# A change to a kernel

A Trainium2 kernel in raw Bass. Each change is traced through the code before it is run; then its result is given, and at the end why.

## The inputs

From the reference program:

~~~python
D_MODEL = 1024
BATCH = 1
SEQ = 1024
DEPTH = 2
CHUNK = 64
N_META = 16
N_A_LAYERS = DEPTH // 2
N_B_LAYERS = DEPTH - N_A_LAYERS
GDN_HEADS = 8
GDN_HEAD_DIM = 128
GDN_WIDTH = GDN_HEADS * GDN_HEAD_DIM
CONV_WIDTH = 4
SB_HEADS = 16
SB_HEAD_DIM = 64
SB_WIDTH = SB_HEADS * SB_HEAD_DIM
SB_BLOCK = 128
D_FF = -(-(8 * D_MODEL) // (3 * 256)) * 256
GDN_IN_COLS = 4 * GDN_WIDTH + 2 * GDN_HEADS
EPS = 1e-6
kernel_name = "yoco_gdn_stickbreaking_hybrid"
_drawn_inputs = setup_inputs
def setup_inputs(seed: int = 0) -> dict:
    key = jax.random.key(seed)
    ks = jax.random.split(key, 20)
    f32 = jnp.float32
    dense = lambda k, shape, fan_in: jax.random.normal(k, shape, f32) * (fan_in ** -0.5)
    gain = lambda k, shape: 1.0 + 0.02 * jax.random.normal(k, shape, f32)
    dt = jnp.exp(jax.random.uniform(ks[5], (N_A_LAYERS, GDN_HEADS), f32, math.log(1e-3), math.log(1e-1)))
    return {
        "x": jax.random.normal(ks[0], (BATCH, SEQ, D_MODEL), f32),
        "meta_tokens": jax.random.normal(ks[1], (N_META, D_MODEL), f32),
        "gdn_norm_g": gain(ks[2], (N_A_LAYERS, D_MODEL)),
        "gdn_w_in": dense(ks[3], (N_A_LAYERS, D_MODEL, GDN_IN_COLS), D_MODEL),
        "gdn_conv_w": dense(ks[4], (N_A_LAYERS, CONV_WIDTH, 3 * GDN_WIDTH), CONV_WIDTH),
        "gdn_a_log": jnp.log(jax.random.uniform(ks[6], (N_A_LAYERS, GDN_HEADS), f32, 1.0, 16.0)),
        "gdn_dt_bias": dt + jnp.log(-jnp.expm1(-dt)),
        "gdn_onorm_g": gain(ks[7], (N_A_LAYERS, GDN_HEAD_DIM)),
        "gdn_w_out": dense(ks[8], (N_A_LAYERS, GDN_WIDTH, D_MODEL), GDN_WIDTH),
        "kv_norm_g": gain(ks[9], (D_MODEL,)),
        "w_kv": dense(ks[10], (D_MODEL, 2 * SB_WIDTH), D_MODEL),
        "sb_norm_g": gain(ks[11], (N_B_LAYERS, D_MODEL)),
        "sb_w_q": dense(ks[12], (N_B_LAYERS, D_MODEL, SB_WIDTH), D_MODEL),
        "sb_w_o": dense(ks[13], (N_B_LAYERS, SB_WIDTH, D_MODEL), SB_WIDTH),
        "ffn_norm_g": gain(ks[14], (DEPTH, D_MODEL)),
        "ffn_w_gate_up": dense(ks[15], (DEPTH, D_MODEL, 2 * D_FF), D_MODEL),
        "ffn_w_down": dense(ks[16], (DEPTH, D_FF, D_MODEL), D_FF),
        "final_norm_g": gain(ks[17], (D_MODEL,)),
    }
def setup_inputs(seed=0):
    import zlib
    import numpy as np
    out = dict(_drawn_inputs(seed))
    spreads = {}
    factors = {'gdn_onorm_g': 4.438,
     'kv_norm_g': 5.395,
     'sb_norm_g': 8.0,
     'ffn_norm_g': 3.021,
     'final_norm_g': 2.872}
    for name, (base, spread) in spreads.items():
        noise = np.random.default_rng([zlib.crc32(name.encode()), seed]).standard_normal(out[name].shape)
        drawn = base * np.exp(spread * noise) if base else spread * noise
        out[name] = __import__('jax').numpy.asarray(drawn.astype(out[name].dtype))
    for name, factor in factors.items():
        out[name] = (out[name] * factor).astype(out[name].dtype)
    return out
~~~

## The kernel

This version passes the check below. Parts that the changes do not touch are left out, as marked.

~~~python
import concourse.bass as bass
from concourse import mybir
from contextlib import ExitStack
F32 = mybir.dt.float32
F32R = mybir.dt.float32r
BF16 = mybir.dt.bfloat16
ALU = mybir.AluOpType
ACT = mybir.ActivationFunctionType
D = 1024
KT = D // 128
SEQ = 1024
META = 16
# ... lines 13 to 17 left out
NC = L // C
# ... lines 19 to 21 left out
BELOW = [(2, 4, 26, 2), (4, 8, 13, 4), (8, 16, 6, 8), (16, 32, 3, 16), (32, 40, 2, 32)]
# ... lines 23 to 44 left out
P_KV = Phase(16, 4, ALL_CH, P_GO)
P_Q = Phase(8, 4, SEQ_CH, P_KV)
# ... lines 47 to 54 left out
CONSTS = 3 + sum(3 if w > 1 << v else 1 for v in range(LEVELS) for _, _, w in level_blocks(1 << v))
UNITS = [(h, i) for big in (7, 6, 5, 4) for h in range(2) for i in (big, 7 - big)]
NU = len(UNITS)
TURNS = [[(0, 1)], [(0, 2)], [(0, 3)], [(0, 3), (3, 1)], [(0, 4), (4, 1)], [(0, 4), (4, 2)], [(0, 4), (4, 3)],
         [(0, 3), (3, 3), (6, 2)]]
V_PARTS = [(0, 4), (4, 4), (8, 1)]
# ... lines 61 to 82 left out
X_OF = [0, 4, 1, 2, 5, 3, 6]
GP = 2 * FG
DOWN_K = [(0, 4), (4, 4), (8, 3)]
NP = GP + 4 * len(DOWN_K)
RING = (4, 5)
STEPS = [(p, i) for i in (0, 2, 6, 1, 3, 4, 5) for p in range(2)] + [(p, i) for p in range(2, GP) for i in range(7)]
for _p in range(GP, NP, 4):
    STEPS += [(p, i) for i in range(5) for p in (_p, _p + 1)] + [(p, i) for p in (_p, _p + 1) for i in (6, 5)]
    STEPS += [(p, i) for p in (_p + 2, _p + 3) for i in range(7)]
STEP_NO = {s: n for n, s in enumerate(STEPS)}
RAW_DONE = [max(STEP_NO[p, i] for i in range(7) if i != 5) for p in range(NP)]
# ... lines 94 to 105 left out
READ_OUT = [max([a + 1 for a, v in enumerate(ADDS) if STEP_NO[v[:2]] <= n], default=0) for n in range(len(STEPS))]
COMPLETE = {(p, b): max(a + 1 for a, v in enumerate(ADDS) if v[0] == p and v[2] == b) for p in range(NP) for b in BLOCKS}
COMPLETE_STEP = {(p, b): max(STEP_NO[v[:2]] for v in ADDS if v[0] == p and v[2] == b) for p in range(NP) for b in BLOCKS}
# ... lines 109 to 113 left out
for _p in [p for p in range(NP) if p % 2 or p >= GP]:
# ... lines 115 to 118 left out
for _p in range(2, NP):
    _n = STEP_NO[_p, 0]
# ... lines 121 to 124 left out
SUM_NO = {s: n for n, s in enumerate([(0, 5), (0, 3), (1, 5), (1, 3), (0, 1), (1, 1), (0, 6), (1, 6)]
# ... lines 126 to 136 left out
def second_tiles(m, l):
    if m.layer:
# ... lines 139 to 141 left out
REFILL_AT = {STEP_NO[GP + 4 * c, 0] + (-3, -1, 1, 2, 4, 5, 7)[o]: (c, i) for c in range(len(DOWN_K)) for o, i in enumerate(REFILL_ORDER)}
def trunk(nc, x, meta_tokens, gdn_norm_g, gdn_w_in, gdn_conv_w, gdn_a_log, gdn_dt_bias, gdn_onorm_g,
# ... lines 144 to 154 left out
    s_in_w = s_in.rearrange("c p (t j) -> t p c j", t=32)
    w_in = gdn_w_in[0].rearrange("(k p) n -> p k n", p=128)
    w_go = gdn_w_out[0].rearrange("(k p) n -> p k n", p=128)
    w_kvv = w_kv.rearrange("(k p) n -> p k n", p=128)
    w_q = sb_w_q[0].rearrange("(k p) n -> p k n", p=128)
    w_o = sb_w_o[0].rearrange("(k p) n -> p k n", p=128)
    w_gu = [ffn_w_gate_up[i].rearrange("(k p) n -> p k n", p=128) for i in range(2)]
    w_dn = [ffn_w_down[i].rearrange("(t p) n -> t p n", p=128) for i in range(2)]
    w_dk = [ffn_w_down[i].rearrange("(t p) n -> p t n", p=128) for i in range(2)]
    ctx = ExitStack()
    with ctx:
        def sem(name):
            return ctx.enter_context(nc.semaphore(name))
        def keep(name, shape, dt=F32):
            return ctx.enter_context(nc.sbuf_tensor(name, shape, dt))
        hT = keep("hT", [128, KT, L])
        ident = keep("ident", [128, 128])
        ones = keep("ones", [128, 128])
        pvec = keep("pvec", [128, 121 + 24])
        epsc = keep("epsc", [128, 4])
        CONV, GN, ON, KVN, SBN, FN, FIN = 0, 96, 104, 105, 113, 121, 137
        class Mill:
            def __init__(self, layer):
                self.layer, self.ring = layer, RING[layer]
                self.halves = 2 - layer
                self.hn = (L, SEQ)[layer] // 2
                self.t00 = (0, META)[layer]
                self.before = (P_GO, P_O)[layer]
                self.QP, self.QF, self.RAW, self.TS, self.RH, self.RL = ([None] * 7 for _ in range(6))
            def weight_block(self, p, i):
                kn, raw = tiles_of(p), self.RAW[p % 2]
                half, col = {0: (0, 0), 1: (0, 0), 2: (1, 0), 6: (1, 0), 3: (0, 128), 4: (1, 128), 5: (0, 0)}[i]
                if i == 5:
# ... lines 188 to 194 stand in the diff
                return self.QL3[:, k:k + kn, :] if q == 3 else self.QP[q][:, k:k + kn, 1, :]
            def q_full(self, q, k, kn):
                return self.QX3[:, k:k + kn, :] if q == 3 else self.QF[q][:, k:k + kn, 1, :]
            def out_block(self, p, b):
                return (self.ua if p % 2 else self.sg)[:, b[0], b[1], :]
            def parts(self, t):
                return t if self.halves == 1 else t.rearrange("p (s n) -> p s n", s=2)
            def acc(self, n):
                if self.halves == 1:
                    return PS[:, (n + 6) % 8, 0:self.hn]
                s = 2 * ((n + (5 if n >= 4 else 3)) % 4)
                return PS[:, s:s + 2, 0:self.hn // 2]
            def total(self, h):
                return PS[:, 4 + h, 0:self.hn] if self.halves == 1 else PS[:, 6 - 6 * h:8 - 6 * h, 0:self.hn // 2]
            def half_stream(self, t, h):
                t0 = self.t00 + self.hn * h
                return hT[:, t, t0:t0 + self.hn]
            def factor(self, h):
                return self.rs[h]
            def gain_of(self, t):
                return pvec[:, FN + 8 * self.layer + t:FN + 8 * self.layer + t + 1]
            def ready(self, l, ch=None):
                if self.layer:
                    return TAKEN0[P_O] + 2 * l + (2 if ch is None else ch + 1)
                return TAKEN0[P_GO] + max(GO_ORDER.index((l, c)) for c in range(3)) + 1
        mills = [Mill(0), Mill(1)]
        for m in mills:
            with ExitStack() as a:
                def ff(name, shape, dt=F32):
                    return a.enter_context(nc.sbuf_tensor(f"{name}_{m.layer}", shape, dt))
                def operand(q):
                    with ExitStack() as b:
                        m.QP[q] = b.enter_context(nc.sbuf_tensor(f"QP{q}_{m.layer}", [128, 4, 2, m.hn], F32R))
                    with ExitStack() as b:
                        m.QF[q] = b.enter_context(nc.sbuf_tensor(f"QF{q}_{m.layer}", [128, 4, 2, m.hn], F32))
                    ff(f"q_space{q}", [128, 8 * m.hn])
                if m.layer:
# ... lines 232 to 238 left out
                if m.layer:
                    ff("ua_pad", [128, 256])
                m.QH3 = ff("QH3", [128, 4, m.hn], F32R)
                with ExitStack() as b:
                    m.QL3 = b.enter_context(nc.sbuf_tensor(f"QL3_{m.layer}", [128, 4, m.hn], F32R))
                m.QX3 = ff("QX3", [128, 4, m.hn])
                if m.layer:
# ... lines 246 to 251 left out
                for s in range(2):
                    m.RAW[s] = ff(f"RAW{s}", [128, KT, 256])
# ... lines 254 to 258 left out
                if m.layer:
# ... lines 260 to 270 left out
        with ExitStack() as a:
            a.enter_context(nc.sbuf_tensor("y_pad", [128, 19168], F32))
            YB = a.enter_context(nc.sbuf_tensor("YB", [128, 2, 2, L], F32R))
            kraw, kWL, kWH = [None] * 4, [None] * 4, [None] * 4
            def kv_slot(s):
                with ExitStack() as b:
                    kraw[s] = b.enter_context(nc.sbuf_tensor(f"kraw{s}", [128, D], F32))
                kWL[s] = a.enter_context(nc.sbuf_tensor(f"kWL{s}", [128, D], F32R))
                kWH[s] = a.enter_context(nc.sbuf_tensor(f"kWH{s}", [128, D], F32R))
            kv_slot(0)
            kv_slot(1)
            a.enter_context(nc.sbuf_tensor("k_pad", [128, 64], F32))
# ... lines 283 to 289 left out
        with ExitStack() as a:
            def over_x(name, shape, dt=F32):
                return a.enter_context(nc.sbuf_tensor(name, shape, dt))
# ... lines 293 to 297 left out
            with ExitStack() as b:
                b.enter_context(nc.sbuf_tensor("xpad", [128, KT, L], F32))
# ... lines 300 to 302 left out
                lastH = b.enter_context(nc.sbuf_tensor("lastH", [128, D], F32R))
                b.enter_context(nc.sbuf_tensor("cin_pad", [128, L + 3 - D], F32))
# ... lines 305 to 308 left out
                lastL = b.enter_context(nc.sbuf_tensor("lastL", [128, D], F32R))
                b.enter_context(nc.sbuf_tensor("abT_pad", [128, L - D], F32))
# ... lines 311 to 315 left out
            with ExitStack() as b:
                raw45 = [b.enter_context(nc.sbuf_tensor(f"raw{s}", [128, D], F32)) for s in (4, 5)]
# ... lines 318 to 323 left out
            with ExitStack() as b:
                b.enter_context(nc.sbuf_tensor("sqb_pad", [128, 64], F32))
                sqb = b.enter_context(nc.sbuf_tensor("sqb", [128, 2, KT, 348], F32))
        with ExitStack() as a:
            def att_x(name, shape, dt=F32):
                return a.enter_context(nc.sbuf_tensor(name, shape, dt))
# ... lines 330 to 339 left out
        with ExitStack() as a:
            def head_only(name, shape):
                return a.enter_context(nc.sbuf_tensor(name, shape, F32))
# ... lines 343 to 356 left out
        with ExitStack() as a:
            def gdn_const(name, shape, dt=F32):
                return a.enter_context(nc.sbuf_tensor(name, shape, dt))
# ... lines 360 to 371 left out
        with ExitStack() as a:
            def att(name, shape, dt=F32):
                return a.enter_context(nc.sbuf_tensor(name, shape, dt))
# ... lines 375 to 395 left out
        with ExitStack() as a:
            def core(name, shape, dt=F32):
                return a.enter_context(nc.sbuf_tensor(name, shape, dt))
            def pair(name, shape):
                return [core(f"{name}_{g}", shape) for g in range(2)]
            dec = [core("dec_0", [C, GW]), dec_1]
            NT, Kde, V, U, attn, Qd, Kd = ([None, None] for _ in range(7))
# ... lines 403 to 427 left out
        with ExitStack() as a:
            raw = [a.enter_context(nc.sbuf_tensor(f"raw{s}", [128, D], F32)) for s in range(4)] + raw45
        WL = [keep(f"WL{s}", [128, D], F32R) for s in range(4)] + WL45
        WH = [keep(f"WH{s}", [128, D], F32R) for s in range(4)] + WH45
        raw, WL, WH = raw + kraw, WL + kWL, WH + kWH
        raw, WL, WH = raw + raw[3:4], WL + [lastL], WH + [lastH]
# ... lines 434 to 449 left out
        ob = sem("ob")
        stored = [sem("stored0"), sem("stored1")]
        o_out = [sem(f"o_out{i}") for i in range(4)]
        block = ctx.enter_context(nc.Block())
        SQ0 = {P_GO: 0, P_KV: 24, P_O: 27}
        ACC0 = {P_GO: 0, P_KV: 21, P_O: 30}
        R0 = {P_GO: 0, P_KV: 2, P_O: 5}
        SQ_END, R_END = 43, 7
        Y0 = {"x": 0, P_KV: 9}
        cs = {}
        for n in ("ss kk tr x xu ft ks up op sp oss rn eg dec vt xc mh ml uf oc orn dm kn nt att u kd r us snew on "
                  "sq m0 lt qk sm2").split():
            cs[n] = [sem(f"c_{n}{g}") for g in range(2)]
        dm0, lt0 = sem("dm0"), sem("lt0")
        c_load, c_loadv, c_gb, c_gs, c_gate, c_s0, x_hi, x_lo, x_lp = (sem(n) for n in (
            "c_load", "c_loadv", "c_gb", "c_gs", "c_gate", "c_s0", "x_hi", "x_lo", "x_lp"))
        def by_head(t):
            return t.rearrange("p (h j) -> p h j", h=HG)
        def lower(t, v):
            first, step, count, width = BELOW[v]
            lead = max(0, first + width - step)
            return t[..., lead:lead + step * count].rearrange(("p (m w) -> p m w" if len(t.shape) == 2 else "p h (m w) -> p h m w"),
                                                              w=step)[..., first - lead:first - lead + width]
        def upper(t, v):
            b, count = 2 << v, BELOW[v][2]
            if v == 4:
                return t[..., 0:96].rearrange(("p (m w) -> p m w" if len(t.shape) == 2 else "p h (m w) -> p h m w"), w=32)[..., 0:3:2, :]
            return t[..., 0:2 * b * count].rearrange(("p (m w) -> p m w" if len(t.shape) == 2 else "p h (m w) -> p h m w"),
                                                     w=2 * b)[..., 0:b]
        def split(t, v):
            return t.rearrange(("p (m w) -> p m w" if len(t.shape) == 2 else "p h (m w) -> p h m w"), w=BELOW[v][3])
        def since(ended, n):
            return ended[0], ended[1] + n
# ... lines 483 to 494 stand in the diff
                return [(ss_r, R0[P_O] + 2)] if m.layer and p == 0 and b[1] else []
            if p <= GP + 1:
                g = p // 2
                if p % 2 == 0:
                    return [since(m.f_a, 4 * (g - 1) + n + 1) if n in (1, 3) else since(m.st_c, 16 * g)]
                return [since({0: m.st_a, 1: m.st_d, 2: m.st_b, 3: m.st_d}[n], 16 * g)]
            return [since(m.f_h, INTO_NO[p - 2, n] + 1)]
        def step_done(p, i):
            return STEP_NO[p, i] + 1
        t_load = [sem("t_load0"), sem("t_load1")]
        (t_vload, t_hi, t_lo, t_zero, t_z, t_kp, t_km, t_p, t_tr, t_ca, t_pv, t_ot, t_oh, t_ol) = (
            sem(f"t_{n}") for n in "vload hi lo zero z kp km p tr ca pv ot oh ol".split())
        PSf = PS[:, :, :].rearrange("p b n -> p (b n)")
        def keys_of(j):
            return (KL0, KH0, QS0) if j == 0 else (set_o if j % 2 else set_e)
        PARTS = [2] * 8 + [1] * 8 + [2] * 8
        def stored_by(l):
            return 16 * (16 + sum(PARTS[l % 2:l + 1:2]))
        def dvT_of(j):
            return dvT1 if j else dvT0
        def dV_of(j):
            return dV12[j % 2] if j else dV0
        def P_of(U):
            return (PB, Psm)[U % 2][U // 2 % 2]
        def PT_of(U):
            return (PTb, PTs)[U % 2][U // 2 % 2]
        def tail_of(U):
            return 512 if U % 2 else 1024
        def q_bank(m, ch):
            return 5 - ch if m % 2 else 6 + ch
        def weights_of(ph, j):
            w = {P_GO: w_go, P_KV: w_kvv, P_Q: w_q, P_O: w_o}[ph]
            return w[:, :, ds(j * 128, 128)]
        def slot3(t):
            return t[:, :].rearrange("p (k n) -> p k n", k=KT)
        TILES = [(0, META, 8)] + [(META + 128 * t, 128, t) for t in range(8)]
# ... lines 531 to 545 left out
        def _(sp):
            def in_weight(j):
                h, s = IN_JOBS[j]
                sp.dma_start(slot3(raw[j % 4]), w_in[:, :, h * 128 + s * D:h * 128 + s * D + 128]).then_inc(raw_in[j % 4], 16)
# ... lines 550 to 577 left out
                if t == 0:
                    for b in range(2):
                        sp.wait_ge(stored[b], 16 * 16)
                else:
                    for g in range(2):
                        sp.wait_ge(cs["on"][g], 2 * t)
                sp.dma_start(Gt[:, :, :], s_in[t, :, 24 * C:32 * C].rearrange("p (t j) -> p t j", j=C)).then_inc(c_gate, 16)
            for c in range(1, NC):
                for g in range(2):
                    sp.wait_ge(cs["eg"][g], c)
                    sp.wait_ge(cs["dm"][g], c)
                sp.dma_start(gBc[:, :, :], s_g[c:c + 1].broadcast_to([128, 8, C])).then_inc(c_gb, 16)
                for g in range(2):
                    sp.wait_ge(cs["kn"][g], c)
                    sp.wait_ge(cs["sq"][g], c)
                sp.dma_start(Xqk[:, :, :], s_in[c, :, 0:16 * C].rearrange("p (t j) -> p t j", j=C)).then_inc(c_load, 16)
                for g in range(2):
                    sp.wait_ge(cs["tr"][g], c)
                sp.dma_start(Xv[:, :, :], s_in[c, :, 16 * C:24 * C].rearrange("p (t j) -> p t j", j=C)).then_inc(c_loadv, 16)
                if c > 1:
                    gate_load(c - 2)
            gate_load(NC - 2)
            for g in range(2):
                sp.wait_ge(cs["up"][g], NC - 1)
                sp.wait_ge(cs["r"][g], NC - 1)
                sp.wait_ge(cs["att"][g], NC)
                sp.wait_ge(cs["op"][g], NC - 1)
                sp.wait_ge(cs["sp"][g], NC - 1)
                sp.wait_ge(cs["ks"][g], NC - 1)
                sp.wait_ge(cs["lt"][g], 6 * (NC - 1))
            def weight(ph, l):
                s = 6 + l % 4 if ph in (P_KV, P_Q) else l % 4
                sp.dma_start(slot3(raw[s]), weights_of(ph, l)).then_inc(raw_in[s], 16)
            def plain(ph, first):
# ... lines 612 to 629 stand in the diff
                sp.wait_ge(*since(m.f_a, 4 * g + 2))
                sp.dma_start(kept(m, g, 0, 2), m.ua[:, :, 0, :]).then_inc(m.st_a[0], 16)
            def keep_rest(m, g):
                sp.wait_ge(*since(m.f_a, 4 * g + 3))
                sp.dma_start(kept(m, g, 2, 1), m.ua[:, 1, 1:2, :]).then_inc(m.st_b[0], 16)
                sp.wait_ge(*since(m.f_x, 4 * g + 2))
                sp.dma_start(kept(m, g, 3, 2), m.sg[:, :, :, :].rearrange("p m h n -> p (m h) n")[:, 0:4:3, :]).then_inc(m.st_c[0], 16)
                sp.wait_ge(*since(m.f_x, 4 * g + 4))
                sp.dma_start(kept(m, g, 5, 2), m.ua[:, :, :, :].rearrange("p m h n -> p (m h) n")[:, 1:3, :]).then_inc(m.st_d[0], 16)
            def refill(m, c, i):
                k0, kn = DOWN_K[c]
                q = X_OF[i]
                sp.wait_ge(*since(m.f_mm, step_done(GP + 4 * c - 1, i)))
                sp.wait_ge(*since({0: m.st_a, 1: m.st_a, 6: m.st_b, 2: m.st_c, 3: m.st_c, 4: m.st_d, 5: m.st_d}[q], 16 * (k0 + kn)))
                sp.dma_start(m.q_full(q, 0, kn), s_a[m.layer][k0:k0 + kn, KEPT[q]].rearrange("g p n -> p g n")).then_inc(m.x_raw[i][0], 16)
            def loads(m):
                for p in range(NP):
# ... lines 647 to 657 stand in the diff
                    if p % 2 and p < GP:
                        keep_first(m, p // 2)
            for l in range(4):
                weight(P_GO, l)
            gate_load(NC - 1)
            for l in range(4, P_GO.jobs):
                sp.wait_ge(mm_chunk, P_GO.mm0 + max(PLACE[P_GO][l - 4, ch] for ch in range(3)) + 1)
                weight(P_GO, l)
                if l < 6:
                    raw_pair(mills[0], l - 4)
            m = mills[0]
            loads(m)
            sp.wait_ge(*since(m.f_mm, step_done(NP - 1, 1)))
            weight(P_KV, 0)
            weight(P_KV, 1)
            sp.wait_ge(*since(m.f_h, INTO_NO[NP - 2, 3] + 1))
            weight(P_KV, 2)
            sp.wait_ge(*since(m.f_mm, len(STEPS)))
            weight(P_KV, 3)
            plain(P_KV, 4)
            for l in range(4):
                sp.wait_ge(mm_chunk, P_Q.mm0 - 3 * (3 - l))
                weight(P_Q, l)
            def load_pair(j):
                KL, KH, QS = keys_of(j)
                for b in range(2):
                    head = slice(64 * b, 64 * b + 64)
                    for half in range(2):
                        rows = slice(64 * half, 64 * half + 64)
                        sp.dma_start(KL[b][rows, :].bitcast(F32), s_kl[j, head]).then_inc(t_load[b], 16)
                        sp.dma_start(QS[b][rows, :].bitcast(F32), (s_qh, s_ql)[half][j, head]).then_inc(t_load[b], 16)
                        sp.dma_start(KH[b][rows, :].bitcast(F32), s_kh[j, head]).then_inc(t_load[b], 16)
            def load_v(j):
# ... lines 691 to 713 left out
            raw_pair(mills[1], 0)
            raw_pair(mills[1], 1)
# ... lines 716 to 727 left out
        def _(pool):
# ... lines 729 to 764 left out
            for i in ON_POOL:
                t0, n, _ = TILES[i]
# ... lines 767 to 786 left out
            def mask(c, k, g):
# ... lines 788 to 794 left out
                if v < 5:
                    n = WIDTH[v]
                    lt = by_head(LT[g][:, 256 * v:256 * v + 256])[:, :, 0:n]
                    _, _, count, width = BELOW[v]
# ... lines 799 to 810 left out
            def decayed(h, g, w):
                dst = (Kde, Qd)[w][h % 2][g]
                pool.wait_ge(cs["kn"][g], h + 1)
# ... lines 814 to 848 left out
                    fade(t, 1)
                if head and h:
                    squares(h, 1)
                if head and h:
                    decayed(h, 0, 0)
                if levels:
                    mask(c, 5, 1)
                    mask(c, 6, 0)
                if head:
                    first_mask(h, 0)
                if levels:
                    mask(c, 6, 1)
                if head:
                    mask(h, 1, 0)
                    first_mask(h, 1)
                if c == -1:
                    pool.wait_ge(mm_chunk, P_GO.mm0)
                    for g in range(2):
                        pool.memset(MB[g][:, :], 0.0).then_inc(c_s0, 1)
                    decayed(0, 0, 0)
                if head:
                    decayed(h, 0, 1)
                    mask(h, 2, 0)
                    mask(h, 3, 0)
                if c == -1:
                    for g in range(2):
                        pool.memset(S[g][:, :], 0.0).then_inc(c_s0, 1)
                        pool.memset(X5[g][0:64, :], 0.0).then_inc(c_s0, 1)
            t0, n = ALL_CH[1]
            for g in range(2):
                pool.wait_ge(x_hi, 3 + g)
                pool.tensor_tensor(XL[:, HG * g:HG * g + HG, t0:t0 + n], onx[:, HG * g:HG * g + HG, t0:t0 + n],
                                   XH[:, HG * g:HG * g + HG, t0:t0 + n].bitcast(F32), ALU.subtract).then_inc(x_lp, 1)
            def mill(m):
# ... lines 883 to 889 stand in the diff
                    elif i == 3:
                        pool.wait_ge(*since(m.f_sum, SUM_NO[p, 5] + 1))
                        out, a, b, op = a21, a21, a11, ALU.subtract
                    elif i == 1:
                        pool.wait_ge(*since(m.f_sum, SUM_NO[p, 3] + 1))
                        pool.wait_ge(*since(m.f_lo, step_done(p, 0)))
                        out, a, b, op = a11, m.weight_block(p, 5), a11, ALU.subtract
                    else:
                        pool.wait_ge(*since(m.f_sum, SUM_NO[p, 1] + 1))
                        pool.wait_ge(*since(m.f_lo, step_done(p, 2)))
                        out, a, b, op = m.weight_block(p, 6), m.weight_block(p, 2), a11, ALU.subtract
                    pool.tensor_tensor(out, a, b, op).then_inc(m.f_sum[0], 1)
                def gate_scaled(p, n):
                    g, b = p // 2, BLOCKS[n]
                    pool.wait_ge(*since(m.f_g, 4 * g + n + 1))
                    pool.tensor_tensor(m.out_block(p, b), m.out_block(p, b), m.factor(b[1]), ALU.mult).then_inc(m.f_r[0], 1)
                def activated(p, n):
                    g, b = p // 2, BLOCKS[n]
                    pool.wait_ge(*since(m.f_d, COMPLETE[p, b]))
                    pool.wait_ge(*since(m.f_r, 4 * g + n + 1))
                    pool.tensor_tensor(m.out_block(p, b), m.out_block(p, b), m.out_block(p - 1, b), ALU.mult).then_inc(m.f_a[0], 1)
                def into_stream(p, n):
                    b = BLOCKS[n]
                    c, j = divmod(p - GP, 4)
                    pool.wait_ge(*since(m.f_d, COMPLETE[p, b]))
                    if c:
                        pool.wait_ge(*since(m.f_h, INTO_NO[p - 4, n] + 1))
                    dst = m.half_stream(2 * j + b[0], b[1])
                    pool.tensor_tensor(dst, dst, m.out_block(p, b), ALU.add).then_inc(m.f_h[0], 1)
                ph = m.before
                for l in range(8):
                    if l:
                        for ch, (t0, n) in enumerate(ph.chunks):
# ... lines 923 to 981 left out
        def _(act):
            def hi(s, count):
                act.wait_ge(raw_in[s], count)
                act.activation(WH[s][:, :], raw[s][:, :], ACT.Copy).then_inc(w_hi, 1)
            def hi_scaled(s, count):
                act.wait_ge(w_gain, count)
                act.activation(WH[s][:, :], raw[s][:, :], ACT.Copy).then_inc(w_hi, 1)
# ... lines 989 to 994 left out
            for col, v in ((GN, gdn_norm_g[0]), (KVN, kv_norm_g), (SBN, sb_norm_g[0])):
                act.dma_start(prow[col:col + 8, :], v.rearrange("(t p) -> t p", p=128)).then_inc(p_in, 16)
# ... lines 997 to 1001 left out
            for i, (t0, n, _) in enumerate(TILES):
# ... lines 1003 to 1039 left out
            def norms(h, g):
                act.wait_ge(cs["ss"][g], h + 1)
                if g or h:
                    act.wait_ge(cs["kn"][1 - g], h + g)
# ... lines 1044 to 1104 left out
            def later_half(c, v, g):
# ... lines 1106 to 1108 left out
                act.activation(dst[:, :, :, b // 2:b], src[:, :, :, b // 2:b], ACT.Copy).then_inc(cs["ml"][g], 1)
# ... lines 1110 to 1184 left out
                if levels:
                    copy_x(c, 4, 1)
                if head:
                    decays(h, 1)
                if levels:
                    copy_x(c, 4, 0)
                if c == NC - 1:
                    hi(1, 16 * (P_GO.slot0[1] + 1))
                    high(1, 0)
                if head:
                    values(h, 0)
                if levels:
                    copy_x(c, 5, 0)
                    copy_x(c, 5, 1)
                if c == NC - 1:
                    high(1, 1)
            high(2, 0)
            high(2, 1)
            def stream_high(t):
                m, p = mills[0], GP + 8 + t // 2
                act.wait_ge(*since(m.f_h, INTO_NO[p, 2 if t % 2 else 3] + 1))
                if t < 2:
                    act.wait_ge(*since(m.f_mm, step_done(NP - 1, 0)))
                elif t < 4:
                    act.wait_ge(*since(m.f_lo, len(STEPS)))
                elif t < 6:
                    act.wait_ge(*since(m.f_mm, step_done(NP - 1, 2)))
                else:
                    act.wait_ge(*since(m.f_mm, len(STEPS)))
                act.activation(y_high(t), hT[:, t, :], ACT.Copy).then_inc(y_hi, 1)
            def mill(m):
                ph = m.before
                def block_high(n):
# ... lines 1218 to 1224 stand in the diff
                        act.wait_ge(*since(m.f_mm, n - m.ring + 1))
                    act.activation(m.RH[n % m.ring][:, 0:kn, :], m.weight_block(p, i), ACT.Copy).then_inc(m.f_hi[0], 1)
                def first_sum(p):
                    act.wait_ge(*since(m.f_mm, step_done(p, 0)))
                    for w in out_free(m, p, (1, 0)):
                        act.wait_ge(*w)
                    act.activation(m.parts(m.out_block(p, (1, 0))), m.acc(STEP_NO[p, 0]), ACT.Copy).then_inc(m.f_t[0], 1)
                def gated(p, n):
                    act.wait_ge(*since(m.f_s, 4 * (p // 2) + n + 1))
                    act.activation(m.out_block(p, BLOCKS[n]), m.out_block(p, BLOCKS[n]), ACT.Silu).then_inc(m.f_g[0], 1)
                def refill_high(c, i):
                    act.wait_ge(*since(m.x_raw[i], 16 * (c + 1)))
                    kn = DOWN_K[c][1]
                    act.activation(m.q_high(X_OF[i], 0, kn), m.q_full(X_OF[i], 0, kn), ACT.Copy).then_inc(m.d_hi[0], 1)
                def gained(dst, t, h, done):
                    act.activation(dst[:, 0, :], m.half_stream(t, h), ACT.Copy, scale=m.gain_of(t)).then_inc(done[0], 1)
                def square(l, ch):
                    act.wait_ge(taken, m.ready(l, ch))
                    t0, n = ph.chunks[ch]
                    if l > 1 or (l == 1 and ch):
                        act.wait_ge(acc_r, ACC0[ph] + ph.nch * (l - 1) + ch)
                    dst = m.square[:, 0:n] if l else m.sums[ch]
                    act.activation(dst, hT[:, l, t0:t0 + n], ACT.Square).then_inc(sq_r, 1)
                def second_sum(k):
                    act.wait_ge(*since(m.q_t, k + 1))
                    act.activation(m.q_high(4, k, 1), m.q_full(4, k, 1), ACT.Copy).then_inc(m.q_b[0], 1)
                if m.layer:
                    for s in (2, 3):
                        hi(s, 16 * (ph.slot0[s] + 1))
                for l in range(8):
                    for ch in range(ph.nch):
                        square(l, ch)
                    act.wait_ge(taken, m.ready(l))
# ... lines 1258 to 1278 left out
                for n in range(1, len(STEPS) + 1):
# ... lines 1280 to 1303 left out
                    if m.layer == 0 and n in Y_AT:
                        for t in Y_AT[n]:
                            stream_high(t)
                    if m.layer == 0 and n == len(STEPS) - 3:
# ... lines 1308 to 1322 left out
            def high_part(l):
# ... lines 1324 to 1326 left out
                done = TAKEN0[P_KV] + 3 * (l + 1) if l < 16 else TAKEN0[P_Q] + 2 * (l - 15)
                act.wait_ge(taken, done)
# ... lines 1329 to 1341 left out
            def take_turned(U, g):
                k0, nb = TURNS[UNITS[U % NU][1]][g]
# ... lines 1344 to 1350 left out
                act.activation(PT_of(U)[:, 128 * k0:128 * (k0 + nb)], PS[:, 4 + n % 2, 0:128 * nb], ACT.Copy).then_inc(t_ca, 1)
            def take_values(j, g):
                k0, nb = V_PARTS[g]
# ... lines 1354 to 1359 left out
                act.activation(dV_of(j)[0:rows, k0:k0 + nb, :].rearrange("p k (q c) -> p k q c", c=64)[:, :, 0:4:3, :],
# ... lines 1361 to 1412 left out
        def _(dve):
            def lo(s, count):
                dve.wait_ge(w_hi, count)
                dve.tensor_tensor(WL[s][:, :], raw[s][:, :], WH[s][:, :].bitcast(F32), ALU.subtract).then_inc(w_lo, 1)
            def gain(s, col, count):
                dve.wait_ge(raw_in[s], count)
                dve.tensor_tensor(slot3(raw[s]), slot3(raw[s]), pvec[:, col:col + KT].unsqueeze(2).broadcast_to([128, KT, 128]),
                                  ALU.mult).then_inc(w_gain, 1)
            def low(i):
                t0, n, _ = TILES[i]
# ... lines 1423 to 1425 left out
            for i, (t0, n, _) in enumerate(TILES):
# ... lines 1427 to 1510 left out
            def unit(h, g):
# ... lines 1512 to 1517 left out
                dve.scalar_tensor_tensor(KQ[g][:, :, 1, :], Xqk[:, HG * g:HG * g + HG, :], GD ** -0.5, by_head(rr[:, 0, :]),
                                         ALU.mult, ALU.mult).then_inc(cs["kn"][g], 1)
# ... lines 1520 to 1592 left out
            def first_m(h, g):
# ... lines 1594 to 1597 left out
                dve.tensor_tensor(split(by_head(MB[g][:, :])[:, :, 0:52], 0), lower(ps3, 0),
                                  lower(ident[0:C, 0:C], 0).unsqueeze(1).broadcast_to([C, HG, 26, 2]), ALU.add).then_inc(cs["mh"][g], 1)
                dve.tensor_tensor(by_head(M[g][:, :]), ps3,
                                  ident[0:C, 0:C].unsqueeze(1).broadcast_to([C, HG, C]), ALU.add).then_inc(cs["u"][g], 1)
            def add_u(c, v, g):
                dve.wait_ge(cs["xu"][g], 6 * c + v + 1)
                if v < 5:
                    dst = upper(by_head(M[g][:, :]), v)
                    y = split(by_head(PS[0:C, 2 * g + 1, 0:4 * WIDTH[v]]), v)
                    if v < 3:
# ... lines 1608 to 1610 left out
                        dve.tensor_tensor(new, y[:, :, 1:2 * n:2, :], old, ALU.add).then_inc(cs["mh"][g], 1)
                        dve.wait_ge(cs["mh"][g], 4 * c + v + 2)
# ... lines 1613 to 1634 left out
                dve.tensor_tensor(o[g][:, :], o[g][:, :], ro[g][:, :], ALU.mult).then_inc(cs["on"][g], 1)
# ... lines 1636 to 1729 left out
            def mill(m):
                ph = m.before
                def block_low(n):
                    p, i = STEPS[n]
                    kn = tiles_of(p)
                    dve.wait_ge(*since(m.f_hi, n + 1))
                    dve.tensor_tensor(m.RL[n % m.ring][:, 0:kn, :], m.weight_block(p, i), m.RH[n % m.ring][:, 0:kn, :].bitcast(F32),
                                      ALU.subtract).then_inc(m.f_lo[0], 1)
# ... lines 1738 to 1779 left out
                def refill_low(c, i):
                    kn = DOWN_K[c][1]
                    dve.wait_ge(*since(m.d_hi, 7 * c + REFILL_ORDER.index(i) + 1))
                    dve.tensor_tensor(m.q_low(X_OF[i], 0, kn), m.q_full(X_OF[i], 0, kn), m.q_high(X_OF[i], 0, kn).bitcast(F32),
                                      ALU.subtract).then_inc(m.d_lo[0], 1)
                def residual(l, ch):
# ... lines 1786 to 1788 left out
                    bank = 2 * (l % 2) + ch if m.layer else GO_BANK[place]
                    dst = hT[:, l, t0:t0 + n]
                    dve.tensor_tensor(dst, PS[:, bank, 0:n], dst, ALU.add).then_inc(taken, 1)
                if m.layer:
# ... lines 1793 to 1797 left out
                for l in range(8):
                    for ch in range(ph.nch):
                        if m.layer or PLACE[ph][l, ch] >= 10:
# ... lines 1801 to 1816 left out
                for n in range(1, len(STEPS) + 1):
# ... lines 1818 to 1839 left out
                    if m.layer == 0 and n == len(STEPS) - 3:
                        gain(6, KVN, 16 * (P_KV.slot0[0] + 1))
                    if m.layer == 0 and n == len(STEPS) - 2:
                        lo(6, P_KV.job0 + 1)
                    if m.layer == 0 and n in Y_AT:
# ... lines 1845 to 1948 left out
        def _(pe):
# ... lines 1950 to 1959 left out
            def turn_in(i):
# ... lines 1961 to 1966 left out
                for half in range(2):
                    for k in range(4):
                        f = 4 * half + k
                        m = pe.transpose(PS[:, 4 + 2 * (i % 2) + half, 128 * k:128 * k + n], xin[0:n, t, 128 * f:128 * f + 128],
# ... lines 1971 to 1983 left out
            def spread_r(i):
                n = TILES[i][1]
                c0 = 128 * ((i - 1) % 4) if i else 0
# ... lines 1987 to 1989 left out
                pe.matmul(PS[:, 6 if i < 5 else 7, c0:c0 + n], ones[:, :], rdiag[:, i % 2, 0:n], start=True, stop=True).then_inc(x_rb, 1)
# ... lines 1991 to 2071 left out
            def key_products(h, g):
                b0 = 4 if g else 6
                pe.wait_ge(cs["kn"][g], h + 1)
# ... lines 2075 to 2088 left out
            def turned(h, g):
                if g:
                    pe.wait_ge(cs["kn"][1], h + 1)
# ... lines 2092 to 2110 left out
            def level_x(c, v, g):
                if v < 5:
                    n = WIDTH[v]
                    if v < 4:
                        pe.wait_ge(cs["mh"][g], 4 * c + v + 1)
                        if v:
                            pe.wait_ge(cs["ml"][g], 3 * c + v)
# ... lines 2118 to 2124 left out
                    else:
                        for i in range(HG):
                            q, h = i // 2, i % 2
                            for r, c0 in ((0, 32), (32, 72)):
                                pe.matmul(PS[64 * h + r:64 * h + r + 32, 2 * g, q * C:(q + 1) * C], M[g][:, i * C + c0:i * C + c0 + 32],
# ... lines 2130 to 2132 left out
                    for i in range(HG):
                        h, c0 = i % 2, 2 * C + 64 * i
                        m = pe.matmul(split(PS[64 * h:64 * h + 64, 2 * g, c0:c0 + n], v), LT[g][:, 256 * v + 64 * i:256 * v + 64 * i + 64],
                                      upper(hd(M[g], i), v), start=True, stop=True, tile_position=(0, 64 * h))
                else:
# ... lines 2138 to 2141 left out
                    for i in range(HG):
                        c0 = 2 * C + 64 * i if i % 2 else 32 * i
                        m = pe.matmul(PS[64:C, 2 * g, c0:c0 + 64], LT[g][:, 1280 + 40 * i:1280 + 40 * i + 40], M[g][:, i * C:i * C + 64],
# ... lines 2145 to 2309 left out
            def mill(m):
                ph = m.before
                def product(n):
                    p, i = STEPS[n]
                    q, kn, acc, cols = X_OF[i], tiles_of(p), m.acc(n), m.hn // m.halves
                    pe.wait_ge(*since(m.f_lo, n + 1))
# ... lines 2316 to 2320 left out
                    for k in range(kn):
# ... lines 2322 to 2327 left out
                        for w, x, first, last in ((wl, xh, k == 0, False), (wh, xl, False, False), (wh, xh, False, k == kn - 1)):
                            if m.halves == 1:
                                done = pe.matmul(acc, w, x, start=first, stop=last)
                            else:
                                pe.matmul(acc[:, 0, :], w, x[:, 0, :], start=first, stop=last)
                                done = pe.matmul(acc[:, 1, :], w, x[:, 1, :], start=first, stop=last)
                    done.then_inc(m.f_mm[0], 1)
                def drained(n):
                    return since(m.f_d, READ_OUT[n]) if STEPS[n][1] else since(m.f_t, STEPS[n][0] + 1)
                def acc_free(n):
                    taken0 = TAKEN0[ph]
                    if m.layer:
# ... lines 2340 to 2343 left out
                def half_total(h):
                    pe.wait_ge(acc_r, ACC0[ph] + ph.nch * 7 - (0 if m.layer == 0 or h else 1))
                    if m.layer:
                        pe.matmul(m.total(h), ones[:, :], m.sum_of[h], start=True, stop=True).then_inc(ss_r, 1)
                    else:
                        pe.wait_ge(*drained(h))
                        for s in range(2):
                            done = pe.matmul(m.total(h)[:, s, :], ones[:, :], m.parts(m.sum_of[h])[:, s, :], start=True, stop=True)
                        done.then_inc(ss_r, 1)
# ... lines 2353 to 2357 left out
            def scores(U):
# ... lines 2359 to 2367 left out
                c0 = 0
                while c0 < n:
                    c1 = min(n, c0 + 512 - (z0 + c0) % 512)
                    z = PSf[:, z0 + c0:z0 + c1]
                    pe.matmul(z, q, KL[h][:, c0:c1], start=True, stop=False)
                    m = pe.matmul(z, q, KH[h][:, c0:c1], start=False, stop=True)
                    c0 = c1
                m.then_inc(t_z, 1)
            def turn_values(j, g):
                k0, nb = V_PARTS[g]
# ... lines 2378 to 2383 left out
                for k in range(nb):
                    rn = META if g == 2 else 128
                    m = pe.transpose(PS[0:rn, 4 + n % 2, 128 * k:128 * k + 128],
                                     dvT_of(j)[:, 128 * (k0 + k):128 * (k0 + k) + rn], ident[:, :])
                m.then_inc(t_tr, 1)
            def turn(U, g):
                i = UNITS[U % NU][1]
                k0, nb = TURNS[i][g]
# ... lines 2392 to 2397 left out
                for k in range(nb):
                    m = pe.transpose(PS[:, 4 + n % 2, 128 * k:128 * k + 128], P[:, 128 * (k0 + k):128 * (k0 + k) + 128], ident[:, :])
# ... lines 2400 to 2402 left out
            def weigh(U):
# ... lines 2404 to 2406 left out
                bank, c0 = 6 + i // 4, 128 * (i % 4)
# ... lines 2408 to 2410 left out
                for k in range(i + 1):
                    for h in range(2):
                        pe.matmul(PS[64 * h:64 * h + 64, bank, c0:c0 + 128], V[:, k, 192 * h:192 * h + 64],
                                  P[h][:, 128 * k:128 * k + 128], start=(k == 0), stop=False, tile_position=(0, 64 * h))
                for h in range(2):
                    m = pe.matmul(PS[64 * h:64 * h + 64, bank, c0 + 96:c0 + 128], V[:, i + 1, 192 * h:192 * h + 64],
# ... lines 2417 to 2432 left out
            def project():
# ... lines 2434 to 2445 left out
                for l in range(P_KV.jobs + P_Q.jobs):
# ... lines 2447 to 2459 left out
                    if l == 0:
# ... lines 2461 to 2466 left out
                        for ch, (t0, n) in enumerate(ph.chunks):
                            for t in TILE_ORDER[6:8]:
                                if ch == 0:
                                    pe.wait_ge(y_lo, Y0[P_KV] + TILE_ORDER.index(t) + 1)
                                done = tile(6, ch, t0, n, t)
                            done.then_inc(mm_chunk, 1)
                        total_kv(0)
                        continue
                    for ch, (t0, n) in enumerate(ph.chunks):
                        if m >= 2:
                            pe.wait_ge(taken, TAKEN0[ph] + ph.nch * (m - 2) + ch + 1)
                        for t in TILE_ORDER:
                            done = tile(6 + l % 4, ph.nch * (m % 2) + ch if ph is P_KV else q_bank(m, ch), t0, n, t)
                        done.then_inc(mm_chunk, 1)
                        if l == 1 and ch > 0:
                            total_kv(ch)
            def final(t):
                b = OUT_BANK[t]
                pe.wait_ge(*since(mills[1].f_h, 4 * (NP - GP)))
# ... lines 2486 to 2529 left out
~~~

## The check

Each version is built for the chip and then run in the instruction-level simulator with its race detector on. The run must end, and the outputs must be finite and agree with the reference within bounds. A version can fail by a data race, a semaphore race, a deadlock, NaN or inf, wrong values, a read of memory that it has not written, or a refusal by the build. The simulator fills memory that was never written with NaN and refuses most reads of bytes that still belong to an earlier tile.

## Change 1, to the kernel above

~~~diff
--- before.py
+++ after.py
@@ -188,7 +188,7 @@
                     return self.TS[p % 2][:, 0:kn, :]
                 if p < GP:
                     return raw[:, 4 * half:4 * half + 4, col:col + 128]
-                return raw[:, half:half + 2 * kn - 1:2, col:col + 128]
+                return raw[:, 4 * half:4 * half + kn, col:col + 128]
             def q_high(self, q, k, kn):
                 return self.QH3[:, k:k + kn, :] if q == 3 else self.QP[q][:, k:k + kn, 0, :]
             def q_low(self, q, k, kn):
@@ -483,12 +483,13 @@
         spare = iter([(cs[n][g], NC) for n in "ss kk tr ft ks up op oss us r sq m0 eg vt kn dm nt att kd uf".split() for g in range(2)]
                      + [(cs[n][g], 6 * NC) for n in "x xu xc u lt".split() for g in range(2)]
                      + [(cs[n][g], 2 * NC) for n in "qk rn dec oc orn on".split() for g in range(2)]
+                     + [(cs["mh"][g], 4 * NC) for g in range(2)] + [(cs["ml"][g], 3 * NC) for g in range(2)]
                      + [(cs[n][g], NC - 1) for n in "sp sm2 snew".split() for g in range(2)])
         for m in mills:
             (m.f_sum, m.f_hi, m.f_lo, m.f_mm, m.f_t, m.f_d, m.f_s, m.f_g, m.f_r, m.f_a, m.f_x, m.f_h, m.q_a, m.q_b, m.q_c, m.q_lo,
              m.q_t, m.q_p, m.q_g, m.d_hi, m.d_lo, m.st_a, m.st_b, m.st_c, m.st_d) = (next(spare) for _ in range(25))
             m.x_raw = [next(spare) for _ in range(7)]
-            m.f_raw = [next(spare) for _ in range(2)]
+            m.f_raw = [[next(spare) for _ in range(2)] for _ in range(2)]
         def out_free(m, p, b):
             n = BLOCKS.index(b)
             if p < 2:
@@ -612,18 +613,27 @@
                 for l in range(first, ph.jobs):
                     sp.wait_ge(mm_chunk, ph.mm0 + ph.nch * (l - 3))
                     weight(ph, l)
-            def raw_pair(m, p):
+            def raw_half(m, p, h):
+                done = m.f_raw[h][p % 2][0]
                 if p < GP:
                     g, up = divmod(p, 2)
                     c0 = FF * up + 256 * g
-                    sp.dma_start(m.RAW[p % 2][:, :, :], w_gu[m.layer][:, :, c0:c0 + 256]).then_inc(m.f_raw[p % 2][0], 16)
+                    sp.dma_start(m.RAW[p % 2][:, 4 * h:4 * h + 4, :], w_gu[m.layer][:, 4 * h:4 * h + 4, c0:c0 + 256]).then_inc(done, 16)
                 else:
                     c, j = divmod(p - GP, 4)
                     k0, kn = DOWN_K[c]
-                    sp.dma_start(m.RAW[p % 2][:, 0:2 * kn, :], w_dk[m.layer][:, 2 * k0:2 * k0 + 2 * kn, 256 * j:256 * j + 256]).then_inc(m.f_raw[p % 2][0], 16)
-            def next_raw(m, p):
+                    sp.dma_start(m.RAW[p % 2][:, 4 * h:4 * h + kn, :],
+                                 w_dk[m.layer][:, 2 * k0 + h:2 * k0 + h + 2 * kn - 1:2, 256 * j:256 * j + 256]).then_inc(done, 16)
+            def raw_pair(m, p):
+                raw_half(m, p, 0)
+                raw_half(m, p, 1)
+            def next_top(m, p):
+                sp.wait_ge(*since(m.f_lo, max(STEP_NO[p - 2, i] for i in (0, 1, 3)) + 1))
+                sp.wait_ge(*since(m.f_sum, SUM_NO[p - 2, 6] + 1))
+                raw_half(m, p, 0)
+            def next_bottom(m, p):
                 sp.wait_ge(*since(m.f_lo, RAW_DONE[p - 2] + 1))
-                raw_pair(m, p)
+                raw_half(m, p, 1)
             def kept(m, g, slot, count):
                 return s_a[m.layer][g, slot:slot + count].rearrange("q p n -> p q n")
             def keep_first(m, g):
@@ -647,11 +657,13 @@
                     if p % 2 == 0 and 2 <= p <= GP:
                         keep_rest(m, p // 2 - 1)
                     chunk = (p + 1 - GP) // 4 if p + 1 >= GP and (p + 1 - GP) % 4 == 0 and p + 1 < NP else None
+                    if p + 2 < NP:
+                        next_top(m, p + 2)
                     if chunk is not None:
                         refill(m, chunk, 0)
                         refill(m, chunk, 1)
                     if p + 2 < NP:
-                        next_raw(m, p + 2)
+                        next_bottom(m, p + 2)
                     if chunk is not None:
                         for i in REFILL_ORDER[2:]:
                             refill(m, chunk, i)
@@ -883,7 +895,8 @@
                 def weight_sum(p, i):
                     a11, a21 = m.weight_block(p, 0), m.weight_block(p, 3)
                     if i == 5:
-                        pool.wait_ge(*since(m.f_raw[p % 2], 16 * (p // 2 + 1)))
+                        for h in range(2):
+                            pool.wait_ge(*since(m.f_raw[h][p % 2], 16 * (p // 2 + 1)))
                         if p > 1:
                             pool.wait_ge(*since(m.f_lo, step_done(p - 2, 5)))
                         out, a, b, op = m.weight_block(p, 5), a21, m.weight_block(p, 4), ALU.add
@@ -1218,7 +1231,7 @@
                     p, i = STEPS[n]
                     kn = tiles_of(p)
                     if i in (0, 2, 4):
-                        act.wait_ge(*since(m.f_raw[p % 2], 16 * (p // 2 + 1)))
+                        act.wait_ge(*since(m.f_raw[1 if i else 0][p % 2], 16 * (p // 2 + 1)))
                     else:
                         act.wait_ge(*since(m.f_sum, SUM_NO[p, i] + 1))
                     if n >= m.ring:
~~~

### Trace

1. Hunks in order.
 - `weight_block`: down panels (p >= GP) read `raw[:, 4*half:4*half+kn]` instead of a step-2 slice.
 - `spare`: four entries added, `mh` at 4·NC and `ml` at 3·NC. `f_raw` becomes a 2×2 table, half by panel parity.
 - `raw_half`, `raw_pair`, `next_top`, `next_bottom`: one DMA per panel becomes two, over rows 0:4 and 4:8 of `RAW[p % 2]`.
 - `loads`: `next_top` stands before refills 0 and 1, `next_bottom` where `next_raw` stood.
 - `weight_sum` i == 5 waits both halves.
 - `block_high` waits the top half for i = 0 and the bottom half for i = 2, 4.

2. Layout. Previously raw row r held DRAM tile 2·k0+r, and half h read rows h, h+2, …, which are tiles 2·k0+h+2k. Now row 4h+k receives `2*k0+h : 2*k0+h+2*kn-1 : 2`, which has kn entries, the same tiles. First chunk, h=1: tiles 1, 3, 5, 7 into rows 4..7. Last chunk (8, 3), h=1: 17:22:2 gives 17, 19, 21. D_FF is 2816, so there are 22 tiles and 21 is in bounds. Rows 3 and 7 are not loaded there, and the reader takes only `4*half:4*half+kn`, rows 0..2 and 4..6. For p < GP, source and destination both take rows 4h..4h+3. Shapes are [128, kn, 256] on both sides and dim 0 remains the partitions, as the Trainium skill's SBUF page requires. Values agree.

3. Arrival of the data. Blocks 0, 1, 3 are top; 2, 6, 4 are bottom; 5 is `TS`. The sum for 5 reads blocks 3 and 4, one from each half, and waits both. Sum 3 waits sum 5; sum 1 waits sum 3; sum 6 waits sum 1. These inherit both arrivals. ScalarE reads block 0 after the top count, blocks 2 and 4 after the bottom count, and blocks 1, 3, 5, 6 after `f_sum`. VectorE's `block_low` waits `f_hi` n+1, so it inherits them. Counts: p=0 and 1 wait 16, p=2 waits 32, and in general 16·(p//2+1), one +16 per half per panel of a parity. Each semaphore has a single DMA in flight, because its next load follows consumption of the former one. The partial-count hazard on the DMA page does not arise.

4. Is the top half overwritten too early? Its readers are the high and low copies of 0, 1 and 3, and sums 5, 3, 1 and 6 (6 reads a11). `next_top(p)` waits `f_lo` past the greatest of steps 0, 1, 3 of p-2. VectorE is strict FIFO, and each low copy waits its high copy. It also waits `f_sum` at `SUM_NO[p - 2, 6] + 1`, after the last reader of a11. Block 5 reads only `TS`. Every reader is therefore covered. Omitting the `f_sum` wait would have left sum 6 open; it is present.

5. Bottom half: the readers are blocks 2, 6, 4 and sums 5 and 6. `RAW_DONE[p - 2] + 1` lies past the low copies of 2, 4 and 6; the low copy of 6 follows its high copy, which follows sum 6, which follows sum 5. Covered. ScalarE's waits on `f_raw[1]` for 2 and 4 are also behind this count, and those on `f_raw[0]` for 0 are behind the top gate.

6. Does the pool of semaphores suffice? The lists give 20·2 + 5·2 + 6·2 + 4 + 3·2 = 72. Each mill takes 25 + 7 + 4 = 36, two mills 72. Exactly enough, as the old 68 matched 2·34. No iterator runs dry.

7. Are 4·NC and 3·NC the true end values? `first_m` adds one to `mh`, and `add_u` adds one for v = 0, 1, 2, followed by `wait_ge(mh, 4*c + v + 2)`: values 4c+2, 4c+3, 4c+4. `level_x` waits 4c+v+1 up to v = 3, that is 4c+4, and the next chunk begins at 4c+5. Four per chunk. For `ml`, the waits are 3c+1, 3c+2, 3c+3, and `later_half` adds one; three per chunk. Over NC chunks the constants hold.

8. Which semaphores moved? Mill 0 keeps entries 0..31 and has f_raw = [nt0, nt1] and [att0, att1]. Mill 1 starts at `kd` instead of `att`; its x_raw[1..4] become mh0, mh1, ml0, ml1, x_raw[5..6] become sp, and f_raw becomes sm2 and snew. The earliest new reuse is `att`, raised by `raw_half(mills[0], 0, 1)`. Could an old wait on `att` meet that DMA? SP executes `sp.wait_ge(cs["att"][g], NC)` beforehand, so the base is reached. It then waits for P_GO matmuls of l = 0 in all three token chunks, the last of which TensorE issues after the core's products; its own `att` waits have passed. Other waiters of `att` lie in lines left out. Mill 1's reuse comes after attention, long after the GDN core.

9. Does placing `next_top` before the refills close a cycle? Take p = GP-1, chunk 0, with s = STEP_NO[GP, 0]. Steps of p are s-7..s-1 in order 0..6. `next_top` needs f_lo at (p,3), step s-4, and sum (p,6). Refills 0 and 1 are due in the engine loops at s-3 and s-1, by `REFILL_AT`. Step s-4 comes before s-3, so the low copy does not need the refill. Sum (p,6) needs `f_lo` of (p,2), step s-5, and sum 1, which needs (p,0), step s-7. None needs refilled data. Refill 0 itself waits only the product of (p,0) and stores already issued.

10. What remains in step 9 is Pool's program order. If Pool runs something before sum (p,6) that needs ScalarE or VectorE work placed after loop s-3, a cycle would form. Those Pool lines are left out. The old code already required sum (p,6) for the high copy of step s-1, so it must precede anything due at s-1. Nothing printed puts such a dependency there. Chunks 1 and 2 have the same shape, since panels `_p + 2` and `_p + 3` also run 0..6. `next_bottom` stays after refills 0 and 1.

11. For other p, top and bottom stand side by side, and the added `f_sum` condition is already implied by `RAW_DONE`, since the high copy of block 6 waits for it. At the tail, p+2 < NP guards both halves. The first `raw_pair` calls of each mill load both halves where one DMA stood, so their ordering with former tenants of `RAW` is unchanged.

12. Weighing: layout, counts, semaphore supply and overwrite ordering all close. The riskiest new access is the early top-half DMA over a11; it is closed by `sp.wait_ge(*since(m.f_sum, SUM_NO[p - 2, 6] + 1))` together with the `f_lo` wait. The residual risk is a hang through Pool's unseen order before a refill, and less so an unseen wait on a reused semaphore. The forecast is that the version passes.

Verdict before the run: it passes the check (chance of passing: 85 in 100).

### Result

The version passed the check. It also gave the right result on a Trainium2 chip.

## Why change 1 passed

A near version failed with a data race:

~~~text
RaceCondition: Single-core race (core 0)
READ(RAW0_0) without proper synchronization with prior op WRITE(RAW0_0) that updates c_nt0 to 202, but this READ only waited on c_nt0 >= 186. The prior op is SDMA packets on HWDGE queue of SP (qSPDynamicHW) engines 0,1,2,3,4,5,6,7,8,9,10,11,12,13,14,15 (#173 on engine 0).
Prior Instruction I-488 :  SP DMACopy wait:S[c_ss0]>=94 out=[dt.float32@RAW0_0_set:[[2048, 128], [512, 4], [1, 256]]] in=[dt.float32@in_ffn_w_down_set:[[1024, 128], [262144, 4], [1, 256]]] queue=qSPDynamicHW mode=Copy oob_is_err=True cce_op=AluOpType.bypass single_packet=False ant_dge_precooked=True  update:S[c_nt0]+=16
[cut]
~~~

From that version to this one:

~~~diff
--- before.py
+++ after.py
@@ -189,5 +189,5 @@
                 if p < GP:
                     return raw[:, 4 * half:4 * half + 4, col:col + 128]
-                return raw[:, half:half + 2 * kn - 1:2, col:col + 128]
+                return raw[:, 4 * half:4 * half + kn, col:col + 128]
             def q_high(self, q, k, kn):
                 return self.QH3[:, k:k + kn, :] if q == 3 else self.QP[q][:, k:k + kn, 0, :]
@@ -623,5 +623,5 @@
                     c, j = divmod(p - GP, 4)
                     k0, kn = DOWN_K[c]
-                    sp.dma_start(m.RAW[p % 2][:, h:h + 2 * kn - 1:2, :],
+                    sp.dma_start(m.RAW[p % 2][:, 4 * h:4 * h + kn, :],
                                  w_dk[m.layer][:, 2 * k0 + h:2 * k0 + h + 2 * kn - 1:2, 256 * j:256 * j + 256]).then_inc(done, 16)
             def raw_pair(m, p):
~~~

The change frees a panel buffer in halves: `next_top` reloads the top half while panel p-2 is still using its bottom half. That is sound only if the new panel's "top" takes no rows of the old panel's "bottom". It could most easily break where gate/up panels give way to down panels, at p = GP and GP+1. There the old panel holds its bottom half in rows 4..7 (`4 * half:4 * half + 4`). The new DMA writes `4 * h:4 * h + kn`, rows 0..3 for h = 0, and `weight_block` reads the same rows. Only top rows are overwritten, and `next_top` waits for their readers.

The near version wrote `h:h + 2 * kn - 1:2`. Its message shows that DMA: `[512, 4], [1, 256]` is a step of two 256-element rows, and `c_nt0` is the first mill's `f_raw[0][0]`, so h = 0: rows 0, 2, 4, 6. Rows 4 and 6 belonged to the old panel's bottom half. The write brings `c_nt0` to 202; the read waited only for 186, one panel load (16) less. So the read belongs to the preceding panel of that parity; the cut message does not name it. For that panel, whose blocks run 0 to 6, `next_top` waits for the low copies up to block 3 and for sum 6, the last sum. What it leaves open is the copies of blocks 4 and 6, both in the bottom half.

The deciding rule comes from the code and the message: a wait covering one half protects only the rows which that half occupies in both layouts.

The trace in hindsight. The forecast was right. Step 2's row map, with steps 4 and 5, decided it: contiguous halves mean top and bottom never share rows. Yet step 2 treats the layout only as a question of values, and step 12 credits the waits alone; the crossing from gate/up to down panels, where the near version broke, is traced in step 9 for a cycle only, never row by row. The recounts hold: 72 semaphores against 2·36, four `mh` and three `ml` per chunk, and steps s-7..s-1. Step 8 rested partly on left-out waiters of `att`, and step 10 on left-out Pool order; the pass settles both doubts for this build, as no semaphore race and no deadlock arose.

To carry over. When a buffer's reload is split into separately released parts, check at every change of layout that the part written by the new load covers only rows of the part already released by the old one, not merely that writer and reader of the new layout agree.
